# A change to a kernel

A Trainium2 kernel in raw Bass. Each change is traced through the code before it is run; then its result is given, and at the end why.

## The inputs

From the reference program:

~~~python
D_MODEL = 1024
BATCH = 1
SEQ = 512
DEPTH = 2
HEAD_DIM = 64
ROPE_THETA = 10000.0
NORM_EPS = 1e-6
D_FF = 4 * D_MODEL
Q_BLOCK = 128
A_HEADS = D_MODEL // (2 * HEAD_DIM)
IDX_HEADS = 4
DSA_TOPK = 256
B_HEADS = D_MODEL // (2 * HEAD_DIM)
B_KV_GROUPS = 2
CMP_BLOCK = 32
CMP_STRIDE = 16
CMP_HIDDEN = 256
SLC_BLOCK = 64
SLC_TOPN = 16
WINDOW = 512
C_HEADS = D_MODEL // (2 * HEAD_DIM)
EVEN_SPLITS = (A_HEADS * HEAD_DIM, HEAD_DIM, HEAD_DIM, IDX_HEADS * HEAD_DIM, HEAD_DIM, IDX_HEADS, B_HEADS * HEAD_DIM, 6 * B_KV_GROUPS * HEAD_DIM, 3 * B_HEADS)
EVEN_IN = sum(EVEN_SPLITS)
EVEN_MIX = (A_HEADS + B_HEADS) * HEAD_DIM
ODD_MIX = C_HEADS * 2 * HEAD_DIM
ODD_IN = 3 * ODD_MIX
DEPTH_2 = 1
GRID_W = 64
N_META = 16
EPS = 1e-6
NA_HEADS = 8
NA_HEAD_DIM = 64
NA_WIDTH = NA_HEADS * NA_HEAD_DIM
NA_WIN_H = 8
NA_WIN_W = 16
HG_HEADS = 4
HG_DK = 128
HG_DV = 128
HG_KDIM = HG_HEADS * HG_DK
HG_VDIM = HG_HEADS * HG_DV
HG_CHUNK = 16
D_FF_2 = 4 * D_MODEL
IN_COLS = sum(IN_SPLIT)
def setup_inputs(seed=0):
    out = dict(first_inputs(seed))
    for name, value in second_inputs(seed + 1).items():
        if name != "x":
            out[name + "_2"] = value
    return out
def setup_inputs(seed=0):
    import zlib
    import numpy as np
    out = dict(_drawn_inputs(seed))
    spreads = {}
    factors = {'even_cmp_pe': 7.324,
     'odd_lambda': 8.0,
     'hg_norm_2': 3.653,
     'na_rpb_2': 8.0,
     'hg_lb_logits_2': 5.391}
    for name, (base, spread) in spreads.items():
        noise = np.random.default_rng([zlib.crc32(name.encode()), seed]).standard_normal(out[name].shape)
        drawn = base * np.exp(spread * noise) if base else spread * noise
        out[name] = jnp.asarray(drawn.astype(out[name].dtype))
    for name, factor in factors.items():
        out[name] = (out[name] * factor).astype(out[name].dtype)
    return out
~~~

## The kernel

This version passes the check below. Parts that the changes do not touch are left out, as marked.

~~~python
import math
from contextlib import ExitStack
import numpy as np
import concourse.bass as bass
from concourse import mybir
F32 = mybir.dt.float32
BF16 = mybir.dt.bfloat16
U8 = mybir.dt.uint8
R32 = mybir.dt.float32r
ALU = mybir.AluOpType
ACT = mybir.ActivationFunctionType
AX = mybir.AxisListType
T = 512
D = 1024
NT = 4
KT = 8
META = 16
# ... lines 18 to 65 left out
class Signal:
# ... lines 67 to 69 left out
    def next(self, *names):
        self.n += self.by
        for name in names:
            assert Signal.counting or self.n <= self.values[name], name
            if Signal.counting:
                self.values[name] = self.n
        return self.sem, self.by
    def at(self, name):
        return self.sem, 1 if Signal.counting else self.values[name]
    def now(self, back=0):
        return self.sem, max(self.n - back * self.by, 1)
# ... lines 81 to 86 left out
def run(*programs):
    for p in programs:
        for _ in p:
            pass
def beside(main, other, n):
    for _ in main:
        for _ in range(n):
            next(other, None)
        yield
    for _ in other:
        yield
def build(nc, ins, out):
    ctx = ExitStack()
    with ctx:
        def sb(name, shape, dt=F32):
            return ctx.enter_context(nc.sbuf_tensor(name, shape, dt))[tuple(slice(None) for _ in shape)]
# ... lines 103 to 107 left out
        banks = ctx.enter_context(nc.psum_tensor("banks", [128, 8, 512], F32))[:, :, :]
        bank = [banks[:, i, :] for i in range(8)]
        h = sb("h", [128, NT, D])
        rows = sb("rows", [NROWS, 128])
        ident = sb("k_c_ident", [128, 128])
# ... lines 113 to 121 left out
        WH = [sb(f"wh{i}", [128, 2048], R32) for i in range(2)]
        WL = [sb(f"wl{i}", [128, 2048], R32) for i in range(2)]
        ARENA = 17920
        arena_at = nc.sbuf_base
        big = sb("big", [128, ARENA])
        hTr = nc.alloc_sbuf_tensor_at("hTr", [128, 16384], R32, offset=arena_at)[:, :]
        cols = sb("cols", [128, 128])
# ... lines 129 to 136 stand in the diff
        cosT = sb("k_c_cos", [128, T])
        sinT = sb("k_c_sin", [128, T])
        rotm = sb("k_c_rot", [128, 128])
# ... lines 140 to 143 left out
        winm = sb("k_c_win", [128, 64])
        lb = sb("lb", [128, 2, 2, 4])
        xs = [big[:, ARENA - (i + 1) * D:ARENA - i * D] for i in range(NT)]
        def region(at, shape):
            n = int(np.prod(shape[1:]))
            assert at + n <= ARENA, (at, shape)
            v = big[0:shape[0], at:at + n]
            return v.rearrange("p (a b) -> p a b", b=shape[2]) if len(shape) == 3 else v
        def regions(at, *shapes):
            views = []
            for shape in shapes:
                views.append(region(at, shape))
                at += int(np.prod(shape[1:]))
            return views, at
# ... lines 158 to 165 left out
        win_in, zero_in, pad_in = signal("win_in", 16), signal("zero_in", 16), signal("pad_in", 16)
        bias_in = [signal(f"bias_in{i}", 16) for i in range(2)]
        hgain_in, stored = signal("hgain_in", 16), signal("stored", 16)
        p_mm, p_turn, p_rot = signal("p_mm"), signal("p_turn"), signal("p_rot")
        p_score, p_flip, p_out, p_cmp, p_hg = [signal(n) for n in ("p_score", "p_flip", "p_out", "p_cmp", "p_hg")]
        a_hi, a_sq, a_part, a_keep, a_rope = [signal(n) for n in ("a_hi", "a_sq", "a_part", "a_keep", "a_rope")]
        a_up, a_exp, a_flip, a_misc, a_hg = [signal(n) for n in ("a_up", "a_exp", "a_flip", "a_misc", "a_hg")]
        v_lo, v_add, v_part, v_keep, v_rope = [signal(n) for n in ("v_lo", "v_add", "v_part", "v_keep", "v_rope")]
        v_norm, v_up, v_max, v_prob, v_top = [signal(n) for n in ("v_norm", "v_up", "v_max", "v_prob", "v_top")]
        v_misc, v_hg = signal("v_misc"), signal("v_hg")
        g_pow, g_cos, g_up, g_misc, g_hg = [signal(n) for n in ("g_pow", "g_cos", "g_up", "g_misc", "g_hg")]
# ... lines 177 to 185 left out
        def tm_piece(key, name, k0, c0, raw=False):
# ... lines 187 to 191 left out
        for k0 in (0, 4):
# ... lines 193 to 206 left out
        for c in range(2):
            src = ins["even_w_out"][:, c * 512:(c + 1) * 512]
# ... lines 209 to 253 left out
        def take(pe, key):
            kts, ncols, _, raw = SPEC[key]
            if Signal.counting:
                ORDER.append(key)
                if not raw:
                    SPLITS.append(key)
            if raw:
                pe.wait_ge(*piece_in[ORDER.index(key) % 2].at(key))
                return stage_of(key).rearrange("p (k n) -> p k n", n=ncols)
            pe.wait_ge(*v_lo.at(key))
            return [x.rearrange("p (k n) -> p k n", n=ncols) for x in halves_of(key)]
        at_split = {}
        def split(e, key, ahead=1):
# ... lines 267 to 284 left out
        engine = {}
# ... lines 286 to 297 left out
        def products(pe, outp, pairs, start, stop):
            n = len(pairs)
            for k, (lh, ll, rh, rl) in enumerate(pairs):
                for m, (x, y) in enumerate(((lh, rh), (lh, rl), (ll, rh))):
                    t = pe.matmul(outp, x, y, start=(start and k == 0 and m == 0), stop=(stop and k == n - 1 and m == 2))
            return t
        def tokens(k, t0, n):
            if t0 == T:
                return uMh[:, k, 0:n], uMl[:, k, 0:n]
            return uTh[:, k, t0:t0 + n], uTl[:, k, t0:t0 + n]
        def fm(pe, outp, w, c0, tag, n0=0, n=T):
            wh, wl = w
            for k in range(KT):
                if tag is not None:
                    pe.wait_ge(*v_part.at((tag, k)))
                t = products(pe, outp, [(wh[:, k, c0:c0 + 128], wl[:, k, c0:c0 + 128], *tokens(k, n0, n))],
                             k == 0, k == KT - 1)
            return t
        def tm(pe, outp, w, t0, part, ncols, k0):
            wh, wl = w
            return products(pe, outp, [(*tokens(k0 + k, t0, part), wh[:, k, 0:ncols], wl[:, k, 0:ncols])
                                       for k in range(4)], k0 == 0, k0 == 4)
# ... lines 320 to 336 left out
        def act_norm(act, tag, gname, g0):
            act.wait_ge(*v_misc.at("cols"))
            for k in range(KT):
                act.wait_ge(*p_turn.at((tag, k)))
                act.activation(uTh[:, k, 0:T], bank[k], ACT.Copy, scale=col(gname, g0 + k)).then_inc(*a_part.next((tag, k)))
            yield
# ... lines 343 to 350 left out
        def dve_norm_twice(dve, tag, gname, g0):
# ... lines 352 to 374 left out
        def pool_norm(pool, tag, twice=False):
            for i in range(NT):
                pool.wait_ge(*v_norm.at((tag, "ms", i)))
                pool.tensor_tensor(nrm[:, i, 5:6], nrm[:, i, 4:5], half[:, 0:1], ALU.pow).then_inc(*g_pow.next((tag, i)))
                if twice:
                    pool.wait_ge(*v_norm.at((tag, "ms2", i)))
                    pool.tensor_tensor(nrm[:, i, 8:9], nrm[:, i, 7:8], half[:, 0:1], ALU.pow).then_inc(
                        *g_pow.next((tag, "2", i)))
            yield
        def pe_add(pe, tag, lhs, nk, ready, free, banks=range(8)):
# ... lines 385 to 400 left out
        def act_add(act, tag, nk, norm=None, gain=False, scratch=None):
# ... lines 402 to 415 left out
        def dve_add(dve, tag, nk, norm=None, gain=False, banks=range(8)):
# ... lines 417 to 494 left out
                def free(pe, c, i):
                    if q < 3:
                        pe.wait_ge(*a_up.at((tag, "relu", q + 1, c * 4 + i)))
                    else:
                        pe.wait_ge(*v_add.at(((tag, "down", 2), c, i)))
# ... lines 500 to 517 left out
        def pool_mlp(pool, tag):
            for q in range(4):
                yield from pool_up(pool, tag, q)
# ... lines 521 to 603 left out
        (qaT, kaT, va, qiT, kiT, qbT, kcT, ksT, vsb, kwT, vcT, vw), at = regions(
            0, [128, 4, T], [128, T], [128, 4, 64], [128, 2, T], [128, T], [128, 4, T], [128, T], [128, T],
            [128, 4, 128], [128, T], [128, T], [128, 4, 128])
# ... lines 607 to 610 left out
        (X_0, X_1, cH, cG, w2s, kcc, vcc), _ = regions(X0, [128, 2, T], [128, 2, T], [128, 4, 62], [128, 4, 62],
                                                      [128, 4, 64], [128, 32], [128, 8, 64])
        X = (X_0, X_1)
# ... lines 614 to 1131 left out
            def free(pe, c, i):
                if c:
                    pe.wait_ge(*v_part.at(("dsa", 3)))
                elif i == 0:
                    pe.wait_ge(*v_rope.at("qa3"))
                else:
                    pe.wait_ge(*a_exp.at(("even", N_UNITS - 1 if i == 3 else N_UNITS - 2, 1)))
            return pe_add(pe, ("out0",), lhs, 8, ready, free, OUT0_BANKS)
        (QT, KTt, V, OQ, lm, lamb, lv, subg, PD0, PD1, PD2, TD0, TD1), _ = regions(
            0, [128, 8, T], [128, 8, T], [128, 4, D], [128, 2, T], [128, 128], [128, 256], [128, 4], [128, 1],
            [128, 528], [128, 528], [128, 528], [128, 528], [128, 528])
# ... lines 1143 to 1223 left out
            dve.tensor_tensor(uMl, meta_y, uMh.bitcast(F32), ALU.subtract).then_inc(*v_part.next("meta"))
# ... lines 1225 to 1308 left out
        def dve_dr(dve):
            for m in range(len(DR) + 1):
# ... lines 1311 to 1313 left out
                if m:
                    name, _, _, dest, _ = DR[m - 1]
# ... lines 1316 to 1350 left out
        def dve_diff_max(dve, n):
            hh, i = DIFF[n]
            for c in range(2):
                dve.wait_ge(*p_score.at(("diff", n, c)))
                dve.tensor_reduce(small[n % 16][:, c:c + 1], diff_bank(n, c)[:, 0:(i + 1) * 128], AX.X, ALU.max,
                                  negate=True).then_inc(*v_max.next(("diff", n, c)))
        def act_diff_exp(act, n):
            hh, i = DIFF[n]
            w, m = (i + 1) * 128, small[n % 16]
            for c in range(2):
# ... lines 1361 to 1366 left out
                act.activation(diff_p(n, c)[:, 0:w], diff_bank(n, c)[:, 0:w], ACT.Exp, bias=m[:, c:c + 1],
                               accum_out=m[:, 2 + c:3 + c]).then_inc(*a_exp.next(("diff", n, c)))
# ... lines 1369 to 1457 left out
        def pe_diff(pe):
            N = len(DIFF)
# ... lines 1460 to 1475 left out
        def act_diff(act):
            N = len(DIFF)
# ... lines 1478 to 1493 left out
        def dve_diff(dve):
            N = len(DIFF)
# ... lines 1496 to 1521 left out
        def pe_out1(pe):
# ... lines 1523 to 1526 left out
            def free(pe, c, i):
                if c:
                    pe.wait_ge(*v_part.at(("rows", 7)))
                elif i < 2:
                    pe.wait_ge(*v_rope.at("dq7"))
# ... lines 1532 to 1538 stand in the diff
            HG1, [128, 4, T], [128, 4, T], [128, 4, T], [META, T], [META, T], [128, 8, 128], [128, 4, 128])
        onT, ohT = nq, hq
        pad = nc.dram_tensor("pad", (8, 15, 128), F32, kind="Internal").ap()
        def pe_nq(pe):
            for f in range(4):
                if f % 2 == 0:
                    w = take(pe, ("nq", f // 2))
                t = fm(pe, bank[f % 4], w, f % 2 * 128, "n4" if f == 0 else None)
                t.then_inc(*p_mm.next(("nq", f), *([("free", ("nq", f // 2))] if f % 2 else [])))
                yield
        def dve_nq(dve):
            for f in range(4):
# ... lines 1551 to 1556 stand in the diff
            for f in range(4):
                if f % 2 == 0:
                    split("act", ("nq", f // 2))
                else:
                    act.wait_ge(*p_mm.at(("nq", f)))
                    act.activation(nq[:, f, :], bank[f][:, ::-1], ACT.Copy, scale=0.125).then_inc(*a_keep.next(("nq", f)))
                yield
        def kept(f, name):
            return (a_keep if f % 2 else v_keep).at((name, f))
        def pe_nk(pe):
            for f in range(4):
                if f % 2 == 0:
                    w = take(pe, ("nk", f // 2))
                pe.wait_ge(*kept(f, "nq"))
                fm(pe, bank[f], w, f % 2 * 128, None).then_inc(*p_mm.next(("nk", f)))
                t = fm(pe, bank[4 + f][:, 0:META], w, f % 2 * 128, None, T, META)
                t.then_inc(*p_mm.next(("nk", f, "meta"), *([("free", ("nk", f // 2))] if f % 2 else [])))
                yield
        def dve_nk(dve):
            for f in range(4):
                if f % 2 == 0:
# ... lines 1578 to 1584 stand in the diff
                if f % 2 == 0:
                    split("act", ("nk", f // 2))
# ... lines 1587 to 1635 stand in the diff
            pool.dma_start(pad.rearrange("h a b -> (h a) b"), ins["c_zero"]).then_inc(*zero_in.next("zero"))
            pool.wait_ge(*zero_in.at("zero"))
# ... lines 1638 to 1767 stand in the diff
            sets = []
            for d in range(2):
                views, at = regions(at, *[[128, T if c == 1 or (c == 0 and d) else T + META] for c in range(3)])
                sets.append(views)
            FQK.append(sets)
        assert at <= HG1
# ... lines 1774 to 1777 left out
        def dve_bounds(dve):
            dve.tensor_tensor(lb[:, :, 0, :], lg[:, :, 1, :], lg[:, :, 0, :], ALU.subtract)
            dve.tensor_tensor(lb[:, :, 1, :], lg[:, :, 0, :], lg[:, :, 1, :], ALU.subtract).then_inc(*v_hg.next("lb0"))
            dve.wait_ge(*a_hg.at("lb"))
            dve.tensor_scalar(lb, lb, 1.0, None, ALU.add).then_inc(*v_hg.next("lb1"))
            dve.wait_ge(*v_hg.now())
            dve.reciprocal(lb, lb).then_inc(*v_hg.next("lb"))
            yield
        def act_bounds(act):
# ... lines 1787 to 1854 stand in the diff
        def pe_z_free(pe, hd, x):
            n = 4 * hd + x - 2
            if n < 0:
                pe.wait_ge(*v_hg.at(("hq", 3)))
            elif n % 4 == 3:
                pe.wait_ge(*v_hg.at((n // 4, "diag")))
            else:
                pe.wait_ge(*a_hg.at((n // 4, "k", n % 4)))
        def pe_gates(pe, hd):
            wh, wl = take(pe, ("z", hd))
            for x, (d, c0, n) in enumerate(GATES):
                b = z_bank(hd, x)[:, 0:n]
                pe_z_free(pe, hd, x)
                for k in range(KT):
# ... lines 1869 to 1871 left out
                    if k == KT - 1:
                        t.then_inc(*p_mm.next(("z", hd, x), *([("free", ("z", hd))] if x == 2 else [])))
# ... lines 1874 to 1889 left out
        def act_gates(act, hd):
            split("act", ("z", hd))
            for x, (d, c0, n) in enumerate(GATES):
                F_, Q_, K_ = FQK[hd % 2][d]
# ... lines 1894 to 1913 left out
        def dve_gates(dve, hd):
            split("dve", ("z", hd))
            for x, (d, c0, n) in enumerate(GATES):
                F_, Q_, K_ = FQK[hd % 2][d]
# ... lines 1918 to 1936 left out
        def pool_gates(pool, hd):
            for x in range(3):
# ... lines 1939 to 1943 left out
                if x == 2:
                    F_, Q_, K_ = FQK[hd % 2][0]
# ... lines 1946 to 1958 left out
        def pe_levels(pe, hd):
            for li in range(7):
                for d in range(2):
                    F_, Q_, K_ = FQK[hd % 2][d]
# ... lines 1963 to 1993 left out
        def pool_levels(pool, hd):
            for li in range(7):
                for d in range(2):
# ... lines 1997 to 2002 left out
                    qv = pairs(Q_, T, m)[:, :, qs, :]
# ... lines 2004 to 2132 left out
            dve.tensor_tensor(oh, oh, r.unsqueeze(2).to_broadcast([128, 4, 128]), ALU.mult).then_inc(*v_hg.next((hd, "on")))
# ... lines 2134 to 2253 left out
        def pe_out2(pe):
            def ready(pe, g):
                pe.wait_ge(*v_part.at(("mix", g * 4 + 3)))
            def free(pe, c, i):
                pe.wait_ge(*v_part.at(("mix", 3)))
# ... lines 2259 to 2297 left out
        def pe_program(pe):
            pe.wait_ge(*rows_in.at("rows"))
            pe.wait_ge(*ident_in.at("ident"))
            pe.transpose(bank[7][:, 0:NROWS], rows[:, :], ident[0:NROWS, 0:NROWS]).then_inc(*p_turn.next("cols"))
# ... lines 2302 to 2309 left out
            for x in range(3):
                pe_er(pe, *divmod(2 + x, 3))
            run(pe_compressed(pe), pe_even(pe))
            run(pe_norm(pe, "n1"), pe_mlp(pe, "mlp0", "n1"))
# ... lines 2314 to 2320 stand in the diff
        def act_program(act):
            engine["act"], at_split["act"] = act, 0
            run(act_squares(act, "n0"))
            split("act", ORDER[0], 0)
            run(act_norm(act, "n0", "mix_norm_g", 0), act_rope(act, r_index))
# ... lines 2326 to 2331 left out
            act_er(act, 1)
            run(act_even(act), act_add(act, ("out0",), 8, "n1", False, (P[3], P[4])))
            run(act_norm(act, "n1", "mlp_norm_g", 0), act_mlp(act, "mlp0", "n2"))
# ... lines 2335 to 2342 stand in the diff
            run(act_norm(act, "n5", "norm_mlp_2", 0), act_mlp(act, "mlp2", "final"))
        def dve_program(dve):
            engine["dve"], at_split["dve"] = dve, 0
# ... lines 2346 to 2356 left out
            split("dve", ("w1", 1, 1))
            dve_gelu(dve)
            run(dve_compressed(dve), dve_even(dve), dve_add(dve, ("out0",), 8, "n1", False, OUT0_BANKS))
            run(dve_norm(dve, "n1", "mlp_norm_g", 0), dve_mlp(dve, "mlp0", "n2"))
            run(dve_norm(dve, "n2", "mix_norm_g", 8), dve_meta(dve), dve_values(dve), dve_lambda(dve))
# ... lines 2362 to 2369 stand in the diff
            run(dve_norm(dve, "n5", "norm_mlp_2", 0), dve_mlp(dve, "mlp2", "final"), dve_final(dve))
        def pool_program(pool):
            pool.dma_start(big[:, X0 + 1792:X0 + 1920], ins["c_causal"]).then_inc(*masks_in.next("masks"))
            pool.dma_start(big[:, X0 + 1920:X0 + 2048], ins["c_cmp"]).then_inc(*masks_in.next("masks"))
            pool.wait_ge(*v_misc.at("half"))
            run(pool_norm(pool, "n0"))
            pool.wait_ge(*masks_in.at("masks"))
            pool.wait_ge(*ident_in.at("ident"))
            pool.tensor_copy(causal, big[:, X0 + 1792:X0 + 1920])
            pool.tensor_copy(cmpm, big[:, X0 + 1920:X0 + 2048])
            pool.tensor_copy(identb, ident).then_inc(*g_misc.next("masks"))
            pool.wait_ge(*piece_in[1].at(ORDER[1]))
            pool.dma_start(big[:, X0:X0 + 1792], ins["c_lev"]).then_inc(*lev_in.next("lev"))
            pool.wait_ge(*lev_in.at("lev"))
            pool.tensor_copy(lev, big[:, X0:X0 + 1792]).then_inc(*g_misc.next("lev"))
# ... lines 2385 to 2390 left out
            run(pool_norm(pool, "n1"), pool_mlp(pool, "mlp0"), pool_norm(pool, "n2"), pool_lambda(pool))
            run(pool_meta(pool), pool_diff(pool))
# ... lines 2393 to 2400 stand in the diff
            pool.wait_ge(*p_turn.at(("n5", 7)))
            pool.dma_start(fgain, bass.AP(ins["norm_final_2"].tensor, 0, [[0, 128], [1, D]])).then_inc(*gain_in.next("final"))
            run(pool_mlp(pool, "mlp2"), pool_norm(pool, "final"))
# ... lines 2404 to 2428 left out
def kernel(**inputs):
# ... lines 2430 to 2435 left out
    for n, a in arrays.items():
        ins[n] = nc.dram_tensor(n, a.shape, mybir.dt.from_np(a.dtype), kind="ExternalInput").ap()
# ... lines 2438 to 2448 left out
~~~

## The check

Each version is built for the chip and then run in the instruction-level simulator with its race detector on. The run must end, and the outputs must be finite and agree with the reference within bounds. A version can fail by a data race, a semaphore race, a deadlock, NaN or inf, wrong values, a read of memory that it has not written, or a refusal by the build. The simulator fills memory that was never written with NaN and refuses most reads of bytes that still belong to an earlier tile.

## Change 1, to the kernel above

~~~diff
--- before.py
+++ after.py
@@ -129,8 +129,10 @@
         lev = sb("lev", [128, 14 * 128], U8)
         nrm = sb("nrm", [128, NT, 16])
         small = [sb(f"sm{i}", [128, 16]) for i in range(16)]
-        P = [sb(f"p{i}", [128, 528]) for i in range(5)]
-        TT = [sb(f"t{i}", [128, 528]) for i in range(4)]
+        PP = sb("p", [128, 5, 528])
+        TP = sb("t", [128, 4, 528])
+        P = [PP[:, i, :] for i in range(5)]
+        TT = [TP[:, i, :] for i in range(4)]
         q_at = nc.sbuf_base
         Q = [sb(f"q{i}", [128, D]) for i in range(2)]
         Qr = nc.alloc_sbuf_tensor_at("qr", [128, 2 * D], R32, offset=q_at)[:, :]
@@ -1532,7 +1534,7 @@
                 else:
                     pe.wait_ge(*a_exp.at(("diff", 31, 1)))
             return pe_add(pe, ("out1",), lhs, 8, ready, free, OUT1_BANKS)
-        (nq, nk, nv, nbr), at = regions(0, [128, 4, T], [128, 4, T + META], [128, 4, T], [128, 2, 896])
+        (nq, nk, nv, nbr), at = regions(0, [128, 4, T], [128, 4, T + 2 * META], [128, 4, T], [128, 2, 896])
         HG0 = 2048
         HG1 = max(at, HG0 + 7040)
         (hv, hsg, hq, nvm, hvm, ST, oh), _ = regions(
@@ -1551,6 +1553,9 @@
                 if f % 2 == 0:
                     split("dve", ("nq", f // 2))
                     dve.wait_ge(*p_mm.at(("nq", f)))
+                    if f == 0:
+                        dve.memset(nk[:, :, T:T + 2 * META], 0.0).then_inc(*v_keep.next("nk zero"))
+                        dve.wait_ge(*v_keep.now())
                     dve.tensor_scalar(nq[:, f, :], bank[f][:, ::-1], 0.125, None, ALU.mult).then_inc(*v_keep.next(("nq", f)))
                 yield
         def act_nq(act):
@@ -1578,7 +1583,10 @@
                     split("dve", ("nk", f // 2))
                     dve.wait_ge(*p_mm.at(("nk", f, "meta")))
                     dve.tensor_copy(nk[:, f, 0:T], bank[f])
-                    dve.tensor_copy(nk[:, f, T:T + META], bank[4 + f][:, 0:META]).then_inc(*v_keep.next(("nk", f)))
+                    for g in range(2):
+                        s = slice(g * 64, (g + 1) * 64)
+                        t = dve.tensor_copy(nk[s, f, T + g * META:T + (g + 1) * META], bank[4 + f][s, 0:META])
+                    t.then_inc(*v_keep.next(("nk", f)))
                 yield
         def act_nk(act):
             for f in range(4):
@@ -1587,49 +1595,42 @@
                 else:
                     act.wait_ge(*p_mm.at(("nk", f, "meta")))
                     act.activation(nk[:, f, 0:T], bank[f], ACT.Copy)
-                    act.activation(nk[:, f, T:T + META], bank[4 + f][:, 0:META], ACT.Copy).then_inc(*a_keep.next(("nk", f)))
-                yield
-        TOK_BANKS = {"nv": (0, 1, 2, 3, 4), "hv": (5, 6, 7, 0, 1), "hg": (2, 3, 4, 5)}
-        def pe_tok(pe, tag, free):
-            bks = TOK_BANKS[tag]
+                    act.wait_ge(*v_keep.at("nk zero"))
+                    for g in range(2):
+                        s = slice(g * 64, (g + 1) * 64)
+                        t = act.activation(nk[s, f, T + g * META:T + (g + 1) * META], bank[4 + f][s, 0:META], ACT.Copy)
+                    t.then_inc(*a_keep.next(("nk", f)))
+                yield
+        def pe_nv(pe):
             for k0 in (0, 4):
-                w = take(pe, (tag, k0))
-                for i, b in enumerate(bks):
+                w = take(pe, ("nv", k0))
+                for i in range(NT + 1):
+                    part = 128 if i < NT else META
                     if k0 == 0:
-                        free(pe, i)
-                    part = 128 if i < NT else META
-                    t = tm(pe, bank[b][0:part, :], w, i * 128, part, 512, k0)
-                    names = [(tag, i)] if k0 else []
-                    if i == len(bks) - 1:
-                        names.append(("free", (tag, k0)))
+                        pe.wait_ge(*kept(i % 4, "nk"))
+                    t = tm(pe, bank[i][0:part, :], w, i * 128, part, 512, k0)
+                    names = [("nv", i)] if k0 else []
+                    if i == NT:
+                        names.append(("free", ("nv", k0)))
                     if names:
                         t.then_inc(*p_mm.next(*names))
             yield
-        def pe_nv(pe):
-            def free(pe, i):
-                pe.wait_ge(*kept(i if i < 4 else 0, "nk"))
-            return pe_tok(pe, "nv", free)
-        def keep_bank(tag, i):
-            dest, meta = {"nv": (nv, nvm), "hv": (hv, hvm)}[tag]
-            b = bank[TOK_BANKS[tag][i]]
-            return (dest[:, i, :], b) if i < NT else (meta, b[0:META, :])
-        def act_tok(act, tag):
+        def act_nv(act):
             for k0 in (0, 4):
-                split("act", (tag, k0))
+                split("act", ("nv", k0))
             for i in (1, 3):
-                dest, b = keep_bank(tag, i)
-                act.wait_ge(*p_mm.at((tag, i)))
-                act.activation(dest, b, ACT.Copy).then_inc(*a_keep.next((tag, i)))
-            yield
-        def dve_tok(dve, tag):
+                act.wait_ge(*p_mm.at(("nv", i)))
+                act.activation(nv[:, i, :], bank[i], ACT.Copy).then_inc(*a_keep.next(("nv", i)))
+            yield
+        def dve_nv(dve):
             for k0 in (0, 4):
-                split("dve", (tag, k0))
+                split("dve", ("nv", k0))
             for i in (0, 2, 4):
-                dest, b = keep_bank(tag, i)
-                dve.wait_ge(*p_mm.at((tag, i)))
-                dve.tensor_copy(dest, b).then_inc(*v_keep.next((tag, i)))
-            yield
-        NB = [nbr[:, i, :] for i in range(2)]
+                dve.wait_ge(*p_mm.at(("nv", i)))
+                dve.tensor_copy(nv[:, i, :] if i < NT else nvm, bank[i] if i < NT else bank[i][0:META, :]).then_inc(
+                    *v_keep.next(("nv", i)))
+            yield
+        NB = [nbr[:, 0, :], nbr[:, 1, :], Q[1][:, 0:896], big[:, at:at + 896]]
         def pool_pad(pool):
             pool.wait_ge(*p_turn.at(("n4", 7)))
             pool.dma_start(winm, ins["c_win"]).then_inc(*win_in.next("win"))
@@ -1638,130 +1639,212 @@
             pool.dma_start(pad[:, :, 48:79], ins["na_rpb_2"].rearrange("o h a b -> (o h) a b")).then_inc(*pad_in.next("pad"))
             pool.wait_ge(*pad_in.at("pad"))
             yield
-        def pool_bias(pool):
-            for hh in range(8):
-                b = NB[hh % 2]
-                if hh >= 2:
-                    pool.wait_ge(*v_max.at(("na", (hh - 2) * 4 + 3, "s")))
-                for e2 in range(2):
-                    src = bass.AP(pad.tensor, hh * 15 * 128 + e2 * 128, [[1, 64], [128, 14], [1, 64]])
-                    pool.dma_start(b[e2 * 64:(e2 + 1) * 64, :].rearrange("p (a b) -> p a b", b=64), src).then_inc(
-                        *bias_in[hh % 2].next(("bias", hh)))
-                if hh == 0:
-                    pool.wait_ge(*win_in.at("win"))
-                pool.wait_ge(*bias_in[hh % 2].at(("bias", hh)))
-                bv = b.rearrange("p (a b) -> p a b", b=64)
-                pool.tensor_tensor(bv, bv, winm.unsqueeze(1).to_broadcast([128, 14, 64]), ALU.add).then_inc(
-                    *g_misc.next(("bias", hh)))
-                yield
-        NA = [(hh, i) for hh in range(8) for i in range(NT)]
-        def na_p(n):
-            return P[n % 5]
-        def na_rows(hh):
-            return slice((hh % 2) * 64, (hh % 2) * 64 + 64)
+        def pool_bias(pool, hh):
+            b = NB[hh % 4]
+            if hh >= 4:
+                pool.wait_ge(*v_max.at(("na", (hh // 2 - 2) * 4 + 3, "s")))
+            elif hh == 2:
+                pool.wait_ge(*v_norm.at(("n4", 3)))
+            for e2 in range(2):
+                src = bass.AP(pad.tensor, hh * 15 * 128 + e2 * 128, [[1, 64], [128, 14], [1, 64]])
+                pool.dma_start(b[e2 * 64:(e2 + 1) * 64, :].rearrange("p (a b) -> p a b", b=64), src).then_inc(
+                    *bias_in[hh % 2].next(("bias", hh)))
+            if hh == 0:
+                pool.wait_ge(*win_in.at("win"))
+            pool.wait_ge(*bias_in[hh % 2].at(("bias", hh)))
+            bv = b.rearrange("p (a b) -> p a b", b=64)
+            pool.tensor_tensor(bv, bv, winm.unsqueeze(1).to_broadcast([128, 14, 64]), ALU.add).then_inc(
+                *g_misc.next(("bias", hh)))
+        NA = [(f, i) for f in range(4) for i in range(NT)]
+        JOBS = [("hq", f) for f in range(4)] + [("hv", i) for i in range(NT + 1)] + [("hg", i) for i in range(NT)]
+        NA_STEPS = len(NA) + 2
+        JOBS_AT = [[] for _ in range(NA_STEPS)]
+        for x in range(2 * len(JOBS)):
+            JOBS_AT[x * (NA_STEPS - 1) // (2 * len(JOBS))].append(divmod(x, 2))
+        job_w = {}
+        def job_bank(jb):
+            kind, x = JOBS[jb]
+            return bank[6 + jb % 2][0:META, :] if x == NT else bank[6 + jb % 2]
+        def job_kept(jb):
+            return (a_keep if jb % 2 else v_keep).at(("job", jb))
+        def pe_job(pe, jb, hf):
+            kind, x = JOBS[jb]
+            if hf == 0:
+                pe.wait_ge(*(job_kept(jb - 2) if jb >= 2 else kept(2 + jb, "nk")))
+            names = [("job", jb)] if hf else []
+            if kind == "hq":
+                if hf == 0 and x % 2 == 0:
+                    job_w[kind] = take(pe, (kind, x // 2))
+                wh, wl = job_w[kind]
+                s = slice(x % 2 * 128, (x % 2 + 1) * 128)
+                t = products(pe, job_bank(jb), [(wh[:, k, s], wl[:, k, s], *tokens(k, 0, T))
+                                                for k in range(hf * 4, hf * 4 + 4)], hf == 0, hf == 1)
+                if hf and x % 2:
+                    names.append(("free", (kind, x // 2)))
+            else:
+                if x == 0:
+                    job_w[kind, hf] = take(pe, (kind, hf * 4))
+                t = tm(pe, job_bank(jb), job_w[kind, hf], x * 128, 128 if x < NT else META, 512, hf * 4)
+                if jb + 1 == len(JOBS) or JOBS[jb + 1][0] != kind:
+                    names.append(("free", (kind, hf * 4)))
+            if names:
+                t.then_inc(*p_mm.next(*names))
+        def job_dest(jb):
+            kind, x = JOBS[jb]
+            return hvm if x == NT else {"hq": hq, "hv": hv, "hg": hsg}[kind][:, x, :]
+        def act_job(act, jb):
+            if jb % 2:
+                act.wait_ge(*p_mm.at(("job", jb)))
+                act.activation(job_dest(jb), job_bank(jb), ACT.Copy).then_inc(*a_keep.next(("job", jb)))
+        def dve_job(dve, jb):
+            if jb % 2 == 0:
+                dve.wait_ge(*p_mm.at(("job", jb)))
+                dve.tensor_copy(job_dest(jb), job_bank(jb)).then_inc(*v_keep.next(("job", jb)))
+        def jobs_done(n):
+            return [jb for jb, hf in JOBS_AT[n - 1] if hf] if 0 < n <= NA_STEPS else []
+        def split_jobs(name, n):
+            for jb, hf in JOBS_AT[n] if n < NA_STEPS else ():
+                kind, x = JOBS[jb]
+                if kind == "hq" and hf == 0 and x % 2 == 0:
+                    split(name, (kind, x // 2))
+                elif kind != "hq" and x == 0:
+                    split(name, (kind, hf * 4))
+        def na_pair(n):
+            return PP[:, 2 * (n % 2):2 * (n % 2) + 2, :]
+        def na_turned(n):
+            return TP[:, 2 * (n % 2):2 * (n % 2) + 2, 0:T]
+        def na_meta(n):
+            return P[4][0:META, (n % 2) * 256:(n % 2 + 1) * 256]
+        NA_META = bank[2][:, 0:2 * META]
+        NA_META_T = bank[2][0:META, 256:512]
         def pe_na_scores(pe, n):
-            hh, i = NA[n]
-            p, f = na_rows(hh), hh // 2
-            qv = nq[p, f, T - (i + 1) * 128:T - i * 128]
-            b0, b1 = bank[2 * n % 4], bank[(2 * n + 1) % 4]
+            f, i = NA[n]
             if n == 0:
-                for x in range(4):
+                for x in range(3):
                     pe.wait_ge(*kept(x, "nv"))
-                pe.wait_ge(*v_keep.at(("nv", 4)))
-            if n >= 2:
-                pe.wait_ge(*v_max.at(("na", n - 2, "s")))
-            pe.matmul(b0, qv, nk[p, f, 0:T], start=True, stop=True)
-            pe.matmul(b1[:, 0:META], qv, nk[p, f, T:T + META], start=True, stop=True).then_inc(*p_score.next(("na", n)))
+            else:
+                pe.wait_ge(*v_max.at(("na", n - 1, "s")))
+            qv = [nq[g * 64:(g + 1) * 64, f, T - (i + 1) * 128:T - i * 128] for g in range(2)]
+            for g in range(2):
+                pe.matmul(bank[g], qv[g], nk[g * 64:(g + 1) * 64, f, 0:T], start=True, stop=True)
+            pe.matmul(NA_META, nq[:, f, T - (i + 1) * 128:T - i * 128], nk[:, f, T:T + 2 * META],
+                      start=True, stop=True).then_inc(*p_score.next(("na", n)))
         def dve_na_max(dve, n):
-            hh, i = NA[n]
-            q, m = na_p(n), small[n % 16]
+            f, i = NA[n]
+            q, m = na_pair(n), small[n % 16]
             o = (6 - 2 * i) * 64
             dve.wait_ge(*p_score.at(("na", n)))
             if i == 0:
-                dve.wait_ge(*g_misc.at(("bias", hh)))
-            if n >= 5:
-                dve.wait_ge(*p_flip.at(("na", n - 5)))
-            dve.tensor_tensor(q[:, 0:T], bank[2 * n % 4], NB[hh % 2][:, o:o + T], ALU.add)
-            dve.tensor_copy(q[:, T:T + META], bank[(2 * n + 1) % 4][:, 0:META]).then_inc(*v_max.next(("na", n, "s")))
+                dve.wait_ge(*g_misc.at(("bias", 2 * f + 1)))
+            if n >= 2:
+                dve.wait_ge(*p_flip.at(("na", n - 2)))
+            for g in range(2):
+                dve.tensor_tensor(q[:, g, 0:T], bank[g], NB[(2 * f + g) % 4][:, o:o + T], ALU.add)
+            dve.tensor_copy(q[:, :, T:T + META], NA_META.rearrange("p (g n) -> p g n", g=2)).then_inc(
+                *v_max.next(("na", n, "s")))
             dve.wait_ge(*v_max.now())
-            dve.tensor_reduce(m[:, 0:1], q, AX.X, ALU.max, negate=True).then_inc(*v_max.next(("na", n)))
+            dve.tensor_reduce(m[:, 0:2], q, AX.X, ALU.max, negate=True).then_inc(*v_max.next(("na", n)))
         def act_na_exp(act, n):
-            q, m = na_p(n), small[n % 16]
+            q, m = na_pair(n), small[n % 16]
             act.wait_ge(*v_max.at(("na", n)))
-            act.activation(q, q, ACT.Exp, bias=m[:, 0:1], accum_out=m[:, 1:2]).then_inc(*a_exp.next(("na", n)))
+            for g in range(2):
+                act.activation(q[:, g, :], q[:, g, :], ACT.Exp, bias=m[:, g:g + 1], accum_out=m[:, 2 + g:3 + g]).then_inc(
+                    *a_exp.next(("na", n, g)))
         def dve_na_prob(dve, n):
-            q, m = na_p(n), small[n % 16]
-            dve.wait_ge(*a_exp.at(("na", n)))
-            dve.reciprocal(m[:, 2:3], m[:, 1:2]).then_inc(*v_prob.next(("na", n, "r")))
+            q, m = na_pair(n), small[n % 16]
+            dve.wait_ge(*a_exp.at(("na", n, 1)))
+            dve.reciprocal(m[:, 4:6], m[:, 2:4]).then_inc(*v_prob.next(("na", n, "r")))
             dve.wait_ge(*v_prob.now())
-            dve.tensor_scalar(q, q, m[:, 2:3], None, ALU.mult).then_inc(*v_prob.next(("na", n)))
+            for g in range(2):
+                t = dve.tensor_scalar(q[:, g, :], q[:, g, :], m[:, 4 + g:5 + g], None, ALU.mult)
+            t.then_inc(*v_prob.next(("na", n)))
         def pe_na_flip(pe, n):
-            q = na_p(n)
+            q = na_pair(n)
             pe.wait_ge(*v_prob.at(("na", n)))
-            if n >= 1:
+            if n:
                 pe.wait_ge(*a_flip.at(("na", n - 1)))
                 pe.wait_ge(*v_misc.at(("na", n - 1)))
-            for k in range(4):
-                pe.transpose(bank[4][:, k * 128:(k + 1) * 128], q[:, k * 128:(k + 1) * 128], ident)
-            pe.transpose(bank[5][0:META, 0:128], q[:, T:T + META], ident).then_inc(*p_flip.next(("na", n)))
+            else:
+                pe.wait_ge(*kept(3, "nv"))
+                pe.wait_ge(*v_keep.at(("nv", 4)))
+            for g in range(2):
+                for k in range(4):
+                    s = slice(k * 128, (k + 1) * 128)
+                    pe.transpose(bank[3 + g][:, s], q[:, g, s], ident)
+            for g in range(2):
+                t = pe.transpose(NA_META_T[:, g * 128:(g + 1) * 128], q[:, g, T:T + META], ident)
+            t.then_inc(*p_flip.next(("na", n)))
         def act_na_flip(act, n):
             act.wait_ge(*p_flip.at(("na", n)))
             if n >= 2:
                 act.wait_ge(*p_out.at(("na", n - 2)))
-            act.activation(TT[2 * n % 4][:, 0:T], bank[4], ACT.Copy).then_inc(*a_flip.next(("na", n)))
+            act.activation(na_turned(n), banks[:, 3:5, :], ACT.Copy).then_inc(*a_flip.next(("na", n)))
         def dve_na_flip(dve, n):
             dve.wait_ge(*p_flip.at(("na", n)))
             if n >= 2:
                 dve.wait_ge(*p_out.at(("na", n - 2)))
-            dve.tensor_copy(TT[(2 * n + 1) % 4][0:META, 0:128], bank[5][0:META, 0:128]).then_inc(*v_misc.next(("na", n)))
+            dve.tensor_copy(na_meta(n), NA_META_T).then_inc(*v_misc.next(("na", n)))
         def pe_na_out(pe, n):
-            hh, i = NA[n]
-            f = hh // 2
-            o = bank[6 + f % 2][na_rows(hh), T - (i + 1) * 128:T - i * 128]
+            f, i = NA[n]
             pe.wait_ge(*a_flip.at(("na", n)))
             pe.wait_ge(*v_misc.at(("na", n)))
-            if f >= 2 and n % 8 == 0:
-                pe.wait_ge(*a_keep.at(("on", f - 2)))
+            if i == 0:
+                pe.wait_ge(*(a_keep.at(("on", f - 1)) if f else kept(1, "nk")))
+            o = [bank[5][g * 64:(g + 1) * 64, T - (i + 1) * 128:T - i * 128] for g in range(2)]
             for k in range(4):
-                pe.matmul(o, nv[:, k, hh * 64:hh * 64 + 64], TT[2 * n % 4][:, k * 128:(k + 1) * 128],
-                          start=(k == 0), stop=False)
-            t = pe.matmul(o, nvm[:, hh * 64:hh * 64 + 64], TT[(2 * n + 1) % 4][0:META, 0:128], start=False, stop=True)
+                for g in range(2):
+                    hh = 2 * f + g
+                    pe.matmul(o[g], nv[:, k, hh * 64:hh * 64 + 64], na_turned(n)[:, g, k * 128:(k + 1) * 128],
+                              start=(k == 0), stop=False)
+            for g in range(2):
+                hh = 2 * f + g
+                t = pe.matmul(o[g], nvm[:, hh * 64:hh * 64 + 64], na_meta(n)[:, g * 128:(g + 1) * 128], start=False, stop=True)
             t.then_inc(*p_out.next(("na", n)))
         def act_na_out(act, n):
-            hh, i = NA[n]
-            if n % 8 == 7:
-                f = hh // 2
+            f, i = NA[n]
+            if i == 3:
                 act.wait_ge(*p_out.at(("na", n)))
-                act.activation(onT[:, f, :], bank[6 + f % 2][:, ::-1], ACT.Copy).then_inc(*a_keep.next(("on", f)))
+                act.activation(onT[:, f, :], bank[5][:, ::-1], ACT.Copy).then_inc(*a_keep.next(("on", f)))
         def pe_na(pe):
             N = len(NA)
-            for n in range(N + 6):
-                if n >= 6:
-                    pe_na_out(pe, n - 6)
-                if 0 <= n - 4 < N:
-                    pe_na_flip(pe, n - 4)
+            for n in range(NA_STEPS):
+                jobs = list(JOBS_AT[n])
+                if jobs:
+                    pe_job(pe, *jobs.pop(0))
+                if n >= 2:
+                    pe_na_out(pe, n - 2)
+                for jb, hf in jobs:
+                    pe_job(pe, jb, hf)
+                if 0 <= n - 1 < N:
+                    pe_na_flip(pe, n - 1)
                 if n < N:
                     pe_na_scores(pe, n)
                 yield
         def act_na(act):
             N = len(NA)
-            for n in range(N + 6):
-                if n >= 6:
-                    act_na_out(act, n - 6)
-                if 0 <= n - 4 < N:
-                    act_na_flip(act, n - 4)
+            for n in range(NA_STEPS + 1):
+                for jb in jobs_done(n):
+                    act_job(act, jb)
                 if 0 <= n - 1 < N:
                     act_na_exp(act, n - 1)
+                if 0 <= n - 2 < N:
+                    act_na_out(act, n - 2)
+                split_jobs("act", n)
+                if 0 <= n - 1 < N:
+                    act_na_flip(act, n - 1)
                 yield
         def dve_na(dve):
             N = len(NA)
-            for n in range(N + 6):
-                if 0 <= n - 4 < N:
-                    dve_na_flip(dve, n - 4)
-                if 0 <= n - 3 < N:
-                    dve_na_prob(dve, n - 3)
+            for n in range(NA_STEPS + 1):
                 if 0 <= n - 1 < N:
                     dve_na_max(dve, n - 1)
+                for jb in jobs_done(n):
+                    dve_job(dve, jb)
+                if 0 <= n - 1 < N:
+                    dve_na_prob(dve, n - 1)
+                split_jobs("dve", n)
+                if 0 <= n - 1 < N:
+                    dve_na_flip(dve, n - 1)
                 yield
         FQK, at = [], HG0
         for s in range(2):
@@ -1787,68 +1870,39 @@
             act.wait_ge(*v_hg.at("lb0"))
             act.activation(lb, lb, ACT.Exp).then_inc(*a_hg.next("lb"))
             yield
-        def pe_hv(pe):
-            def free(pe, i):
-                if i == 0:
-                    pe.wait_ge(*a_keep.at(("on", 3)))
-            return pe_tok(pe, "hv", free)
-        def pe_hg(pe):
-            return pe_tok(pe, "hg", lambda pe, i: pe.wait_ge(*v_keep.at(("hv", 0))) if i == 3 else None)
         hgain = Q[0][:, 0:T]
         def pool_gain(pool):
             pool.wait_ge(*a_hg.at("lb"))
             pool.dma_start(hgain, bass.AP(ins["hg_norm_2"].tensor, 0, [[0, 128], [1, T]])).then_inc(*hgain_in.next("hgain"))
             yield
+        def act_silu(act):
+            for f in range(4):
+                act.wait_ge(*job_kept(f))
+                act.wait_ge(*p_flip.at(("na", 15)))
+                act.activation(P[f][:, 0:T], hq[:, f, :], ACT.Sigmoid).then_inc(*a_hg.next(("hq", f)))
+            yield
+        def dve_silu(dve):
+            for f in range(4):
+                dve.wait_ge(*a_hg.at(("hq", f)))
+                dve.tensor_tensor(hq[:, f, :], P[f][:, 0:T], hq[:, f, :], ALU.mult).then_inc(*v_hg.next(("hq", f)))
+            yield
         def act_gain(act):
-            for k0 in (0, 4):
-                split("act", ("hg", k0))
             for i in range(NT):
-                act.wait_ge(*p_mm.at(("hg", i)))
-                act.activation(P[i][:, 0:T], bank[TOK_BANKS["hg"][i]], ACT.Sigmoid).then_inc(*a_hg.next(("hg", i)))
+                act.wait_ge(*job_kept(9 + i))
+                act.wait_ge(*p_out.at(("na", 15)))
+                act.activation(TT[i][:, 0:T], hsg[:, i, :], ACT.Sigmoid).then_inc(*a_hg.next(("hg", i)))
             yield
         def dve_gain(dve):
-            for k0 in (0, 4):
-                split("dve", ("hg", k0))
             for i in range(NT):
                 dve.wait_ge(*a_hg.at(("hg", i)))
-                dve.tensor_tensor(P[i][:, 0:T], P[i][:, 0:T], bank[TOK_BANKS["hg"][i]], ALU.mult).then_inc(
-                    *v_hg.next(("silu", i)))
+                dve.tensor_tensor(hsg[:, i, :], TT[i][:, 0:T], hsg[:, i, :], ALU.mult).then_inc(*v_hg.next(("silu", i)))
             yield
         def pool_silu_gain(pool):
             pool.wait_ge(*hgain_in.at("hgain"))
             for i in range(NT):
                 pool.wait_ge(*v_hg.at(("silu", i)))
-                pool.tensor_tensor(hsg[:, i, :], P[i][:, 0:T], hgain, ALU.mult).then_inc(*g_hg.next(("hsg", i)))
-            yield
-        HQ_P = (4, 0, 1, 2)
-        def pe_hq(pe):
-            for f in range(4):
-                if f % 2 == 0:
-                    w = take(pe, ("hq", f // 2))
-                if f == 0:
-                    pe.wait_ge(*kept(3, "hv"))
-                    pe.wait_ge(*v_keep.at(("hv", 4)))
-                if f == 2:
-                    pe.wait_ge(*v_hg.at(("silu", 1)))
-                t = fm(pe, bank[f], w, f % 2 * 128, None)
-                t.then_inc(*p_mm.next(("hq", f), *([("free", ("hq", f // 2))] if f % 2 else [])))
-                yield
-        def act_hq(act):
-            for f in range(4):
-                if f % 2 == 0:
-                    split("act", ("hq", f // 2))
-                act.wait_ge(*p_mm.at(("hq", f)))
-                if f:
-                    act.wait_ge(*g_hg.at(("hsg", f - 1)))
-                act.activation(P[HQ_P[f]][:, 0:T], bank[f], ACT.Sigmoid).then_inc(*a_hg.next(("hq", f)))
-                yield
-        def dve_hq(dve):
-            for f in range(4):
-                if f % 2 == 0:
-                    split("dve", ("hq", f // 2))
-                dve.wait_ge(*a_hg.at(("hq", f)))
-                dve.tensor_tensor(hq[:, f, :], P[HQ_P[f]][:, 0:T], bank[f], ALU.mult).then_inc(*v_hg.next(("hq", f)))
-                yield
+                pool.tensor_tensor(hsg[:, i, :], hsg[:, i, :], hgain, ALU.mult).then_inc(*g_hg.next(("hsg", i)))
+            yield
         GATES = ((0, 0, T), (0, T, META), (1, 0, T))
         def z_bank(hd, x):
             return bank[(4 * hd + x) % 2]
@@ -2314,7 +2368,6 @@
             run(pe_norm(pe, "n2"), pe_values(pe), pe_meta_columns(pe), pe_diff(pe))
             run(pe_norm(pe, "n3"), pe_mlp(pe, "mlp1", "n3"))
             run(pe_norm(pe, "n4"), pe_nq(pe), pe_nk(pe), pe_nv(pe), pe_na(pe))
-            run(pe_hv(pe), pe_hg(pe), pe_hq(pe))
             run(heads_of(lambda hd: pe_gates(pe, hd), lambda hd: pe_levels(pe, hd), lambda hd: pe_rest(pe, hd)))
             run(beside(pe_mixing(pe, 0), pe_rest(pe, 3), 2), pe_mixing(pe, 1), pe_out2(pe))
             run(pe_norm(pe, "n5"), pe_mlp(pe, "mlp2", "n5"))
@@ -2335,8 +2388,8 @@
             run(act_norm(act, "n2", "mix_norm_g", 8), act_meta(act), act_values(act), act_lambda(act), act_meta_columns(act))
             run(act_diff(act), act_add(act, ("out1",), 8, "n3"))
             run(act_norm(act, "n3", "mlp_norm_g", 8), act_mlp(act, "mlp1", "n4", True))
-            run(act_norm(act, "n4", "norm_mix_2", 0), act_nq(act), act_nk(act), act_tok(act, "nv"), act_na(act))
-            run(act_bounds(act), act_tok(act, "hv"), act_gain(act), act_hq(act))
+            run(act_norm(act, "n4", "norm_mix_2", 0), act_nq(act), act_nk(act), act_nv(act), act_bounds(act), act_na(act))
+            run(act_silu(act), act_gain(act))
             run(heads_of(lambda hd: act_gates(act, hd), lambda hd: iter(range(14)), lambda hd: act_rest(act, hd)))
             run(beside(act_mixing(act, 0), act_rest(act, 3), 2), act_mixing(act, 1), act_mixed(act))
             run(act_add(act, ("out2",), 8, "n5"))
@@ -2362,8 +2415,8 @@
             run(dve_meta_columns(dve), dve_meta_rest(dve))
             run(dve_diff(dve), dve_add(dve, ("out1",), 8, "n3", False, OUT1_BANKS))
             run(dve_norm(dve, "n3", "mlp_norm_g", 8), dve_mlp(dve, "mlp1", "n4", True))
-            run(dve_norm_twice(dve, "n4", "norm_mix_2", 0), dve_nq(dve), dve_nk(dve), dve_tok(dve, "nv"), dve_na(dve))
-            run(dve_bounds(dve), dve_tok(dve, "hv"), dve_gain(dve), dve_hq(dve))
+            run(dve_norm_twice(dve, "n4", "norm_mix_2", 0), dve_nq(dve), dve_nk(dve), dve_nv(dve), dve_bounds(dve), dve_na(dve))
+            run(dve_silu(dve), dve_gain(dve))
             run(heads_of(lambda hd: dve_gates(dve, hd), lambda hd: dve_levels(dve, hd), lambda hd: dve_rest(dve, hd)))
             run(beside(dve_mixing(dve, 0), dve_rest(dve, 3), 2), dve_mixing(dve, 1), dve_mixed(dve))
             run(dve_add(dve, ("out2",), 8, "n5"))
@@ -2393,8 +2446,12 @@
             run(pool_norm(pool, "n3"))
             pool.wait_ge(*p_turn.at(("n3", 7)))
             pool.dma_start(fgain, bass.AP(ins["final_norm_g"].tensor, 0, [[0, 128], [1, D]])).then_inc(*gain_in.next("fg"))
-            run(pool_mlp(pool, "mlp1"), pool_norm(pool, "n4", True), pool_pad(pool), pool_bias(pool))
-            run(pool_gain(pool), pool_silu_gain(pool))
+            run(pool_mlp(pool, "mlp1"), pool_norm(pool, "n4", True), pool_pad(pool))
+            for hh in range(8):
+                pool_bias(pool, hh)
+                if hh == 1:
+                    run(pool_gain(pool))
+            run(pool_silu_gain(pool))
             run(heads_of(lambda hd: pool_gates(pool, hd), lambda hd: pool_levels(pool, hd), lambda hd: pool_rest(pool, hd)))
             run(pool_rest(pool, 3), pool_mixing(pool))
             run(pool_norm(pool, "n5"))
~~~

### Trace

1. Hunks in order.
 - P and TT become slices of PP [128,5,528] and TP [128,4,528].
 - nk widens to T+2*META and its tail is zeroed, signalled by "nk zero".
 - nk meta goes to per-head-half columns.
 - The nv/hv/hg token helper becomes pe_nv, act_nv and dve_nv, and hq/hv/hg become 13 jobs on banks 6 and 7.
 - NB gets four slots, and pool_bias becomes per-head.
 - NA works on head pairs: scores in banks 0 and 1, meta scores and turned meta both in bank 2, flips in banks 3 and 4, output in bank 5.
 - Silu and gain now read SBUF copies.
 - The program lists are reordered.

2. Arena. nq 2048 + nk 4*544=2176 + nv 2048 + nbr 1792 gives at=8064. NB[3] covers 8064..8960. HG1=max(8064, 9088)=9088, as before, so NB[3] ends below hv. From 9088, hv, hsg and hq reach 15232, nvm and hvm 16256, ST 17280 and oh 17792, under 17920. This closes.

3. Is the block-diagonal meta product right? The memset zeroes nk columns 512..543 for all f. Head half g is then copied into rows g*64..g*64+63, columns T+g*16. DVE waits `v_keep.now()` after the memset and ACT waits `v_keep.at("nk zero")`. The 128-row product of nq with nk[:, f, T:T+32] therefore gives head 2f in columns 0..15 and head 2f+1 in 16..31. Rows a half does not fill hold zero, so no NaN enters. The values are right.

4. Bias slots. For hh=4, slot 0 was last read by pair 0, and the wait is v_max ("na",3,"s"), issued after both adds of n=3. For hh=7 the wait is n=7, the last reader of slot 3. DVE waits g_misc ("bias",2f+1), whose count includes head 2f. Each bias_in semaphore has one DMA pair outstanding, because Pool waits before going on. Q[1] is guarded by v_norm ("n4",3) and by the earlier p_turn ("n4",7). This closes on printed lines, apart from the norm body, which is left out.

5. Jobs. JOBS_AT is x*17//26. Job 0 starts at step 0 on bank 6 behind kept(2,"nk"), and job 1 on bank 7 behind kept(3,"nk"); nk meta used bank 4+f, so those are the right readers. In the middle, (8,0) falls at step 10, (8,1) and (9,0) at 11, and (9,1) at 12. Splitting ("hg",0) at step 11 needs ("free",("hv",0)), which (8,0) gives at step 10. Splitting ("hg",4) at step 12 needs (8,1) from step 11. Job 9 half 0 needs job 7 kept: its second half is x=15, step 9, so it is kept at step 10. At the end, (12,1) is x=25, step 16, and is evacuated at step 17 by the loops of NA_STEPS+1=19 trips. No cycle appears. Each bank-6 or bank-7 group finishes before that bank's next group starts, so no has_written bits are cleared early.

6. SBUF slots in NA. q pair n%2 is rewritten by dve_na_max(n) after p_flip(n-2). TP pair and P[4] half n%2 are rewritten after p_out(n-2). Normalised q is read by PE only after v_prob. The reduction of [128,2,528] gives m[:,0:2], the sums land in m[:,2:4] and the reciprocals in m[:,4:6]. Closed.

7. Output bank 5. At i=0, PE waits a_keep ("on",f-1), or kept(1,"nk") for f=0. The two heads write partitions 0..63 and 64..127, different quadrants, so the interleaved start flags do not clear each other. ACT reads after p_out at i=3. Closed.

8. Banks 0 and 1, then 3 and 4. scores(n) rewrites 0 and 1 after v_max ("na",n-1,"s"), the completion of the adds that read them. flip(n) rewrites 3 and 4 after a_flip(n-1). Both are ordered.

9. Bank 2 has two tenants: `NA_META = bank[2][:, 0:2 * META]` and `NA_META_T = bank[2][0:META, 256:512]`. Does anything keep PE's meta score write away from DVE's read of the turned meta? At PE step 1, pe_na_flip(0) ends with p_flip ("na",0), then pe_na_scores(1) waits only `v_max.at(("na", 0, "s"))`, already met, since flip(0) waited v_prob(0), later on DVE. PE then issues bank 0, bank 1 and `pe.matmul(NA_META, ...)`. Meanwhile dve_na_flip(0) wakes on p_flip(0), runs `dve.tensor_copy(na_meta(n), NA_META_T)` and increments v_misc ("na",0). PE first waits on v_misc ("na",0) in pe_na_out(0) or pe_na_flip(1), both at step 2, after scores(1).

10. Could another wait cover it? A job at the head of PE step 1 comes before flip(0). At step 1 nothing stands between flip(0) and scores(1). In the middle, n=8: flip(7), then scores(8) behind v_max (7,"s"), and the copy of 7 is again free. The last trip is n=15 with flip(14). DVE may even be delayed by split_jobs, which stands between prob and flip, pushing the read into the matmul.

11. What is touched: PE writes bank 2 partitions 0..127, while DVE reads bank 2 partitions 0..15. The columns are disjoint (0..31 against 256..511), so the bytes do not overlap, but bank and quadrant 0 are shared. The Trainium skill's PSUM page says a TensorE write and a VectorE read on one bank and quadrant collide even at disjoint columns, and that the guard must be by bank and quadrant, not by address. The old code had turned meta in bank 5 and scores in banks 0..3, so it had no such pair. The suspicion stands.

12. Remaining places. act_silu writes P[f] after p_flip 15, and act_gain writes TT[i] after p_out 15. pe_z_free now waits on v_hg ("hq",3), which precedes the gain steps; the z banks 0 and 1 have no gain reader any more. The scratch used by the gate bodies is left out. The bounds pair crosses lb0 and lb without a cycle, and pool_gain needs only a_hg "lb".

13. Weighing. Values, slots and job order close. The one fault is the missing order between dve_na_flip(n-1) and the NA_META matmul of scores(n), present from the second pair on. The expected result is a PSUM bank conflict reported as a race. The doubt is whether the detector judges by bank or only by bytes.

Verdict before the run: it fails with a data race (chance of passing: 35 in 100).

### Result

The version failed with a data race.

~~~text
PsumBankConflict: PSUM bank conflict (core 0): DVE READ(banks) and the earlier PE WRITE(banks) both use PSUM bank 2, partitions 0-31, and nothing orders them: the earlier instruction is PE instruction #6352 and engine DVE is only synchronized with PE instructions through #6349.
Prior Instruction I-10932 :  PE Matmult out=[dt.float32@banks_set+1024:[[4096, 128], [1, 32]]] in=[dt.float32@big_set+2560:[[17920, 128], [1, 32]], dt.float32@big_set+256:[[17920, 128], [1, 128]]] start_tensor_calc=True stop_tensor_calc=True tile_size=(128, 128) tile_position=(0, 0)  update:S[p_score]++1
Current Instruction I-16983 : DVE TensorCopy wait:S[p_flip]>=93 out=[dt.float32@p_set+2112:[[2640, 16], [1, 256]]] in=[dt.float32@banks_set+1280:[[4096, 16], [1, 256]]]  update:S[v_misc]++1
~~~

## Trying a fix

Step 9 found this. PE #6352 is the `NA_META` matmul of scores(1), at bank 2 columns 0..31. DVE's read is `dve_na_flip(0)` of `NA_META_T`, offset 1280. Its `p_flip` wait reaches only PE #6349. PE must wait on that copy's `v_misc` increment before the matmul.

~~~diff
--- before.py
+++ after.py
@@ -1728,4 +1728,6 @@
             for g in range(2):
                 pe.matmul(bank[g], qv[g], nk[g * 64:(g + 1) * 64, f, 0:T], start=True, stop=True)
+            if n:
+                pe.wait_ge(*v_misc.at(("na", n - 1)))
             pe.matmul(NA_META, nq[:, f, T - (i + 1) * 128:T - i * 128], nk[:, f, T:T + 2 * META],
                       start=True, stop=True).then_inc(*p_score.next(("na", n)))
~~~

The wait puts every meta score write after the previous turned copy. DVE reaches that copy in trip n using scores n-1, flip n-1 and jobs that PE issues before scores(n), so no printed cycle appears. The remaining risk is a fault hidden behind the first one: a left-out wait in `split`, or gate scratch overlapping `P` or `TT` while the gain steps still use them. Passing is more likely than not. Chance of passing: 72 in 100.

The patched version deadlocked.

~~~text
DeadlockException: Deadlock detected!
simulate(): machine quiescent with 35 timeline(s) still parked — deadlock:
  core 0 I-11132: parked on DeviceAcquire { device: Engine { engine: PE, component: WAIT_STAGE }, role: OTHER, parts: DeviceParts { mask: 65535, mode: 0 } }
  core 0 I-11132: parked on SemWait { wait: SyncWait { sync_type: semaphore, id: 152, ant_name: Some("v_misc"), wait_mode: sem_ge_imm, wait_value: Some(36), wait_reg: None }, receive_overhead_ns: 29 }
  core 0 I-11134: parked on DeviceAcquire { device: Engine { engine: PE, component: WAIT_STAGE }, role: OTHER, parts: DeviceParts { mask: 65535, mode: 0 } }
  core 0 I-11135: parked on DeviceAcquire { device: Engine { engine: PE, component: WAIT_STAGE }, role: OTHER, parts: DeviceParts { mask: 65535, mode: 0 } }
[cut]
~~~

### A second try, on top of the first

The first race is gone; a hidden deadlock now shows. The message is cut and names no `n`. From race-build I-10932, counting PE instructions puts I-11132 at about the new wait in scores(5), for `v_misc` of pair 4. The first try's waits are met up to there. DVE's trip 5 runs `split_jobs` before `dve_na_flip(4)`. With `ahead=1`, `split` of ("hv",4) likely also splits ("hg",0), whose halves need ("free",("hv",0)). PE gives that at job (8,0), step 10, so out(4) would block anyway. The change's `split_jobs` calls ("hv",4) at step 5; ("hg",4) at step 12 would likewise ask for ("hg",0), freed at (12,0), step 15. One repair is to delay each call until that free, yet precede the next take.

~~~diff
--- before.py
+++ after.py
@@ -1708,6 +1708,10 @@
                 if kind == "hq" and hf == 0 and x % 2 == 0:
                     split(name, (kind, x // 2))
-                elif kind != "hq" and x == 0:
-                    split(name, (kind, hf * 4))
+                elif kind == "hv" and x == 0 and hf == 0:
+                    split(name, ("hv", 0))
+                elif kind == "hg" and x == 0:
+                    split(name, ("hg", 0) if hf else ("hv", 4))
+                elif jb + 1 == len(JOBS) and hf == 0:
+                    split(name, ("hg", 4))
         def na_pair(n):
             return PP[:, 2 * (n % 2):2 * (n % 2) + 2, :]
~~~

The calls keep their order. ("hv",4) moves to trip 11, after (8,0) at step 10; ("hg",0) to trip 12, after (8,1) at step 11; ("hg",4) to trip 15, where PE reaches (12,0) before flip(14) and scores(15). Each piece is still split before its take. The risk is that the left-out `split` looks ahead differently, or that gate scratch races with the gain steps; a pass remains somewhat likelier than not. Chance of passing: 66 in 100.

The patched version passed the check.

The run confirms both patches together: the conflict and the deadlock are gone, though the patched version was not run on a chip. The patch cures. DVE's turned meta copy no longer overlaps the next `NA_META` matmul, and each moved `split_jobs` call now comes where PE can reach the job that frees the buffer its look-ahead asks for without needing anything behind that call. How `split` looks ahead is inferred, since its body is left out, and no run tested the new `split_jobs` alone.

## Why change 1 failed

The rule is per bank and 32-partition quadrant, in the message and on the Trainium skill's PSUM page. That page reports `PSUM_COLLISION` and wrong read data on the chip even at disjoint columns, so a chip would be harmed whenever the two overlap in time (not run). Before the change, turned meta had a bank of its own, apart from the scores.

The second fault has another rule: an engine must not wait for a weight buffer to be freed by work that itself depends on that engine's later instructions. The old `pe_tok` used the `k0 == 0` piece for all tokens before the other, so it was freed while ACT and DVE stood in `split`. The jobs alternate the halves per token, and both pieces stay in use until the last token. An early look-ahead split then holds up the flips between which those tokens run. The body of `split` is left out, so that it looks one piece ahead is inferred. The pass supports it: PE takes ("hv",4) at step 5, while `split_jobs` first names that key at trip 11, so an earlier call must have split it.

The trace in hindsight. Step 9 decided it, naming flip(0) and scores(1), the very pair in the message; step 11 supplied the bank and quadrant rule. The result settles step 13's doubt: the detector judges this pair, PE and DVE in one PSUM bank, by bank and partitions, not by bytes.

Step 13 calls the missing order "The one fault" and step 5 says "No cycle appears". The first try's deadlock, and the pass once the `split_jobs` calls were moved, speak against both. Step 5's recounted steps 10, 11, 11, 12 for (8,0), (8,1), (9,0), (9,1) hold. What it misses likely lies in the left-out body of `split`, which has `ahead=1`: the call for one piece asks for the buffer of the next.

Step 12 slips in one side remark: it says the z banks 0 and 1 have no gain reader "any more", but the old gain read banks 2 to 5 (`"hg": (2, 3, 4, 5)`), never 0 or 1. Nothing turns on it. Step 4 also leans on the left-out norm body, as it says.

To carry over. When a change puts two uses of PSUM into one bank, list each engine's accesses per bank and 32-partition quadrant, and find what orders every two of them that come from different engines, reads and writes alike, however far apart the columns lie. When it interleaves work that shares weight buffers, set each split call, with its look-ahead, against the step that frees the buffer.
